# A change to a kernel

A Trainium2 kernel in raw Bass for eight cores. Each change is traced through the code before it is run; then its result is given, and at the end why.

## The inputs

From the reference program:

~~~python
D_MODEL = 1024
BATCH = 16
SEQ = 256
DEPTH = 1
DEC_BATCH = 8
DEC_SEQ = 2048
PAST_LEN = 256
GRID_W = 64
HEAD_DIM = 64
NA_HEADS = 8
NA_ROWS = 8
NA_COLS = 16
SWA_HEADS = 8
SWA_KV_HEADS = 2
SWA_GROUPS = SWA_HEADS // SWA_KV_HEADS
SWA_WINDOW = 128
BLOCK = 128
FFN_DIM = 2816
ROPE_BASE = 10000.0
EPS = 1e-6
NEG_INF = -1e30
N_MOD = 9
NA_WIDTH = NA_HEADS * HEAD_DIM
SWA_Q_WIDTH = SWA_HEADS * HEAD_DIM
SWA_KV_WIDTH = SWA_KV_HEADS * HEAD_DIM
IN_SPLITS = (NA_WIDTH, 2 * NA_WIDTH, 3 * NA_WIDTH,
             3 * NA_WIDTH + SWA_Q_WIDTH,
             3 * NA_WIDTH + SWA_Q_WIDTH + SWA_KV_WIDTH,
             3 * NA_WIDTH + SWA_Q_WIDTH + 2 * SWA_KV_WIDTH)
IN_COLS = IN_SPLITS[-1] + 2 * D_MODEL
def setup_inputs(seed: int = 0) -> dict:
    key = jax.random.key(seed)
    ks = jax.random.split(key, 32)
    nrm = lambda k, shape, s: jax.random.normal(k, shape, jnp.float32) * s
    D, F = D_MODEL, FFN_DIM
    return {
        "x_prompt": nrm(ks[0], (BATCH, SEQ, D), 1.0),
        "x_sample": nrm(ks[1], (DEC_BATCH, DEC_SEQ, D), 1.0),
        "cache_na_k": nrm(ks[2], (DEC_BATCH, DEPTH, PAST_LEN, NA_HEADS, HEAD_DIM), 1.0),
        "cache_na_v": nrm(ks[3], (DEC_BATCH, DEPTH, PAST_LEN, NA_HEADS, HEAD_DIM), 1.0),
        "cache_swa_k": nrm(ks[4], (DEC_BATCH, DEPTH, PAST_LEN, SWA_KV_HEADS, HEAD_DIM), 1.0),
        "cache_swa_v": nrm(ks[5], (DEC_BATCH, DEPTH, PAST_LEN, SWA_KV_HEADS, HEAD_DIM), 1.0),
        "c": nrm(ks[6], (DEC_BATCH, D), 1.0),
        "c_ctx": nrm(ks[7], (D,), 1.0),
        "w_ada": nrm(ks[8], (DEPTH, D, N_MOD * D), 0.5 * D ** -0.5),
        "b_ada": nrm(ks[9], (DEPTH, N_MOD * D), 0.01),
        "norm_ffn1": 1.0 + nrm(ks[10], (DEPTH, D), 0.01),
        "ffn1_w_gate": nrm(ks[11], (DEPTH, D, F), D ** -0.5),
        "ffn1_w_up": nrm(ks[12], (DEPTH, D, F), D ** -0.5),
        "ffn1_w_down": nrm(ks[13], (DEPTH, F, D), F ** -0.5),
        "norm_mix": 1.0 + nrm(ks[14], (DEPTH, D), 0.01),
        "w_in": nrm(ks[15], (DEPTH, D, IN_COLS), D ** -0.5),
        "na_rel_bias": nrm(ks[16], (DEPTH, NA_HEADS, 2 * NA_ROWS - 1, 2 * NA_COLS - 1), 0.1),
        "swa_sink": nrm(ks[17], (DEPTH, SWA_HEADS), 0.5),
        "w_branch_na": nrm(ks[18], (DEPTH, NA_WIDTH, D), NA_WIDTH ** -0.5),
        "w_branch_swa": nrm(ks[19], (DEPTH, SWA_Q_WIDTH, D), SWA_Q_WIDTH ** -0.5),
        "w_out": nrm(ks[20], (DEPTH, D, D), D ** -0.5),
        "norm_ffn2": 1.0 + nrm(ks[21], (DEPTH, D), 0.01),
        "ffn2_w_gate": nrm(ks[22], (DEPTH, D, F), D ** -0.5),
        "ffn2_w_up": nrm(ks[23], (DEPTH, D, F), D ** -0.5),
        "ffn2_w_down": nrm(ks[24], (DEPTH, F, D), F ** -0.5),
        "norm_final": 1.0 + nrm(ks[25], (D,), 0.01),
    }
~~~

## The kernel

This version passes the check below. Parts that the changes do not touch are left out, as marked.

~~~python
import numpy as np
from contextlib import ExitStack
import concourse.bass as bass
import concourse.mybir as mybir
from concourse.bass_utils import run_bass_kernel_spmd
F32 = mybir.dt.float32
BF16 = mybir.dt.bfloat16
AF = mybir.ActivationFunctionType
ALU = mybir.AluOpType
D = 1024
FF = 2816
NCH = 8
NF = 22
T = 2560
TS = 2048
TILE = 512
NT = 5
EPS = 1e-6
NEG = -30000.0
G = 2
NG = NF // G
LOOK = 3
SLOTS = (0, 2, 6)
HOME = (4, 0, 1, 2, 3)
ADDED = [(1, 0), (1, 1), (1, 2)] + [(2, t) for t in range(1, 5)] + [(3, t) for t in range(4)]
COLS = ((0, 24), (9, 31), (25, 31), (41, 23))
SEGS = (("n01", 0, 8, (0, 1), 0), ("n23", 0, 8, (2, 3), 0), ("t01", 0, 8, (0, 1), 1), ("t23", 0, 8, (2, 3), 1),
        ("b01", 0, 8, (0, 1), 2), ("b23", 0, 8, (2, 3), 2), ("above", 8, 4, (0, 1, 2, 3), 0), ("below", -3, 3, (0, 1, 2, 3), 0))
SEG_N = {s[0]: s[2] * sum(COLS[b][1] for b in s[3]) for s in SEGS}
SEG_AT = {}
for _s in SEGS:
    SEG_AT[_s[0]] = sum(SEG_N[n] for n in SEG_AT)
BIAS_N = sum(SEG_N.values()) + 1
class Use:
    def __init__(self, b, need, full, done):
        self.b, self.need, self.full, self.done = b, need, full, done
        self.step = None
class Banks:
    def __init__(self):
        self.freed, self.filled, self.turn = [0] * 8, [0] * 8, {}
    def take(self, b, readers=1):
        u = Use(b, self.freed[b], self.filled[b] + 1, self.freed[b] + readers)
        self.freed[b] += readers
        self.filled[b] += 1
        return u
    def ring(self, name, ids, readers=1):
        i = self.turn.get(name, 0)
        self.turn[name] = i + 1
        return self.take(ids[i % len(ids)], readers)
class Step:
    def __init__(self, br, c, kind, t, n, **more):
        self.br, self.c, self.kind, self.t, self.n = br, c, kind, t, n
        self.m = more.get("m", 0)
        self.g, self.row0, self.seg = more.get("g", 0), more.get("row0", 0), more.get("seg")
        self.parts = more.get("parts", ())
        self.first = self.final = False
        self.no = self.bias_no = self.unit = None
        self.slot, self.prev = 0, None
def steps_of(br, c):
    out = []
    for t in range(4):
        own = [Step(br, c, "ctx", t, TILE, m=m) for m in range(2)]
        if br == 0:
            pre = "t" if t == 0 else "b" if t == 3 else "n"
            for half in ("01", "23"):
                own.append(Step(br, c, "na", t, SEG_N[pre + half], g=t, row0=0, seg=pre + half))
            if t > 0:
                own.append(Step(br, c, "na", t, SEG_N["above"], g=t - 1, row0=0, seg="above"))
            if t < 3:
                own.append(Step(br, c, "na", t, SEG_N["below"], g=t + 1, row0=5, seg="below"))
        else:
            for m, pair in enumerate(((4 * t + 1, 4 * t - 1), (4 * t + 2, 4 * t + 4), (4 * t, 4 * t + 3))):
                parts = [(mb, max(4 * t, mb - 1), min(4 * t + 3, mb + 1)) for mb in pair if 0 <= mb < 16]
                own.append(Step(br, c, "band", t, sum(128 * (n1 - n0 + 1) for _, n0, n1 in parts), parts=parts, m=m))
        own.insert(3, own.pop(1))
        own[0].first = own[-1].final = True
        out += own
    own = [Step(br, c, "pr", 4, TILE, m=m) for m in range(2)]
    own[0].first = own[-1].final = True
    return out + own
def build():
    nc = bass.Bass("TRN2", target_bir_lowering=False)
    def din(name, shape):
        return nc.dram_tensor(name, shape, F32, kind="ExternalInput").ap()
    def dout(name, shape):
        return nc.dram_tensor(name, shape, F32, kind="ExternalOutput").ap()
# ... lines 87 to 110 left out
    scrX = nc.dram_tensor("scrX", [NT, 128, 4096], F32).ap()
    B = Banks()
    u_ada, u_st, u_pj, gu, dn, u_mg, u_wo = {}, {}, {}, {}, {}, {}, {}
    plan = []
    def ada(piece):
        u_ada[piece] = B.take(7)
        plan.append(("ada", piece))
        if piece >= 4 and piece + 3 < 18:
            plan.append(("ld_ada", piece + 3))
    def norm(n, t):
        u_st[n, t] = B.take(7)
        plan.append(("st", n, t))
    def proj(*key):
        readers = 2 if key in stores else 1
        u_pj[key] = B.ring("pj", range(6), readers)
        plan.append(("pj",) + key)
    def down(ph, g, t, dc):
        dn[ph, g, t, dc] = B.ring("dn", (4, 5, 6))
        plan.append(("dn", ph, g, t, dc))
        if t == 4 and dc == 7 and g + 2 < NG:
            plan.append(("ld_d", ph, g + 2))
    def squares(n, t, cs=range(NCH)):
        plan.append(("sq", n, t, cs))
    def scale(n, t, cs=range(NCH)):
        plan.append(("nm", n, t, cs))
    def out_proj(t, sq=None, nm=None):
        for dc in range(NCH):
            u_wo[t, dc] = B.ring("gu", range(4))
            plan.append(("wo", t, dc))
            if nm:
                scale(*nm, range(dc, dc + 1))
            at0 = 0 if sq in ADDED else 2
            if sq and dc in (at0, at0 + 2):
                squares(*sq, range(2 * (dc - at0), 2 * (dc - at0) + 4))
        if sq:
            norm(*sq)
    stores = {}
    for blk in range(16, 20):
        stores["vn", 0, blk] = len(stores)
    for c in range(4):
        stores["kn", c, 4] = len(stores)
    stores["vs", 0, 4] = len(stores)
    stores["ks", 0, 4] = len(stores)
    FIRST = [(g, t) for t in range(NT) for g in range(2)]
    MIDDLE = [(g, t) for g in range(2, NG - 2) for t in range(NT)]
    LAST = ([(9, 0), (9, 1), (10, 0), (9, 2), (10, 1), (9, 3), (10, 2), (9, 4), (10, 3), (10, 4)],
            [(9, 0), (9, 1), (10, 0), (10, 1), (9, 2), (10, 2), (9, 3), (10, 3), (9, 4), (10, 4)])
    SQ = {0: {(0, 1): (0, 2), (1, 1): (0, 3), (1, 2): (0, 4), (10, 1): (1, 0), (10, 2): (1, 1), (10, 3): (1, 2)},
          2: {(1, 0): (2, 2), (1, 1): (2, 3), (1, 2): (2, 4), (9, 2): (3, 0), (9, 3): (3, 1), (9, 4): (3, 2), (10, 4): (3, 3)}}
    NM = {0: {(1, 1): (0, 2), (0, 2): (0, 3, 0), (1, 2): (0, 3, 4), (0, 3): (0, 4, 0), (1, 3): (0, 4, 4), (9, 3): (1, 0, 0), (10, 2): (1, 0, 4), (9, 4): (1, 1, 0),
              (10, 3): (1, 1, 4), (10, 4): (1, 2)},
          2: {(0, 0): (2, 1), (0, 1): (2, 2, 0), (1, 1): (2, 2, 4), (0, 3): (2, 4, 0), (1, 3): (2, 4, 4), (10, 2): (3, 0, 0),
              (9, 3): (3, 0, 4), (10, 3): (3, 1, 0), (9, 4): (3, 1, 4), (10, 4): (3, 2)}}
    fsteps, fno = [], {}
    def feed_forward(ph):
        pend = []
        order = FIRST + MIDDLE + LAST[ph // 2]
        for k, (g, t) in enumerate(order):
            fno[ph, g, t] = len(fsteps)
            fsteps.append((ph, g, t))
            first = ph == 0 and g < 2 and t == 0
            sq, nm = SQ[ph].get((g, t)), NM[ph].get((g, t))
            soon = SQ[ph].get(order[k + 1]) if k + 1 < len(order) else None
            todo = []
            if not first:
                todo = [(*key, dc) for key in pend for dc in range(NCH)]
                pend = []
            if ph == 0 and (g, t) == (0, 1):
                pend = [todo[8][:2]]
                todo = todo[:8]
            if ph == 2 and (g, t) in ((0, 1), (0, 2)):
                out_proj(t + 2, nm=(2, 3) if t == 2 else None)
            for q in range(4):
                j, what = q // 2, ("gate", "up")[q % 2]
                gu[ph, g, t, j, what] = B.ring("gu", range(4))
                plan.append((what, ph, g, t, j))
                if q == 3 and t == 4 and g + 2 < NG:
                    plan.append(("ld_gu", ph, g + 2))
                if ph == 0 and (g, t, q) == (0, 1, 0):
                    for piece in (4, 5):
                        ada(piece)
                if ph == 0 and g > 0 and q == 3 and (t == 1 or (t == 3 and g in (2, 4))):
                    ada(6 + len([1 for p in u_ada if p >= 6]))
                if sq and sq not in ADDED and q < 2:
                    squares(*sq, range(4 * q, 4 * q + 4))
                if sq in ADDED and q == 0:
                    squares(*sq, range(6, 8))
                if soon in ADDED and q > 0:
                    squares(*soon, range(2 * q - 2, 2 * q))
                if sq and q == 3:
                    norm(*sq)
                if (ph, g, t) == (0, 1, 0) and q == 1:
                    norm(0, 1)
                if nm and len(nm) == 3:
                    scale(*nm[:2], range(nm[2] + q, nm[2] + q + 1))
                n = len(todo) // 4
                for i, (g1, t1, dc) in enumerate(todo[n * q:n * q + n]):
                    down(ph, g1, t1, dc)
                    if nm and len(nm) == 2 and i < 2:
                        scale(*nm, range(2 * q + i, 2 * q + i + 1))
                if nm and not todo:
                    scale(*nm, range(2 * q, 2 * q + 2))
                if (ph, g, t) == (0, 1, 0) and q >= 2:
                    scale(0, 1, range(4 * q - 8, 4 * q - 4))
            if (ph, g, t) == (0, 0, 0):
                squares(0, 1)
            pend.append((g, t))
        if ph == 0:
            squares(1, 3)
        for dc in range(NCH):
            down(ph, *pend[0], dc)
    for piece in range(4):
        plan.append(("ld_ada", piece))
    plan += [("ld_gu", 0, 0), ("ld_gu", 0, 1), ("ld_d", 0, 0), ("ld_ada", 4), ("ld_ada", 5), ("ld_d", 0, 1), ("ld_ada", 6)]
    squares(0, 0)
    norm(0, 0)
    for piece in range(4):
        ada(piece)
    scale(0, 0)
    feed_forward(0)
    plan.append(("mixers",))
    for t in range(NT):
        if t == 1:
            squares(1, 4)
        for b in range(4):
            proj("vn", 0, 4 * t + b)
            if t < 2 and b == 1:
                norm(1, 3 + t)
            if t == 0 and b >= 2:
                scale(1, 3, range(4 * b - 8, 4 * b - 4))
            if t == 2 and b < 2:
                scale(1, 4, range(4 * b, 4 * b + 4))
        proj("qn", 0, t)
        proj("kn", 0, t)
    before_att = list(B.freed)
    steps, units, biased, steps_end, ended = [], [], [], {}, []
    slots = {"turn": 0, 0: None, 1: None, 2: None}
    def slot(user):
        i = slots["turn"] % 3
        slots["turn"] += 1
        before, slots[i] = slots[i], user
        return SLOTS[i], before
    def fillers(keys):
        uses = []
        b, before = slot(uses)
        for j, key in enumerate(keys):
            u = B.take(b + j, 2 if key in stores else 1)
            u.step = before if isinstance(before, Step) else None
            u_pj[key] = u
            uses.append(u)
            plan.append(("pj",) + key)
    for br in range(2):
        if br == 1:
            for t in range(NT):
                fillers([("ks", 0, t), ("qs", 0, t)])
        queue = [s for c in range(4) for s in steps_of(br, c)]
        for i in range(len(queue) + LOOK):
            if i < len(queue):
                s = queue[i]
                s.no = len(steps)
                steps.append(s)
                if s.kind in ("na", "band"):
                    s.bias_no = len(biased)
                    biased.append(s)
                if s.first:
                    units.append(s)
                s.unit = len(units) - 1
                s.slot, s.prev = slot(s)
                steps_end[br, s.c] = len(steps)
                plan.append(("S", s))
            if ended:
                plan.append(("div", ended.pop(0)))
            if i >= LOOK:
                s = queue[i - LOOK]
                if s.first:
                    if br == 0:
                        fillers([("qn", s.c + 1, s.t), ("kn", s.c + 1, s.t)] if s.c < 3 else [("vs", 0, s.t)])
                    elif s.c < 3:
                        fillers([("qs", s.c + 1, s.t)])
                plan.append(("PV", s))
                if s.final:
                    ended.append(s)
        plan.append(("div", ended.pop(0)))
    for dc in range(NCH):
        for t in range(NT):
            u_mg[dc, t] = [B.ring("mg", range(4)) for _ in range(4)]
            plan.append(("mg", dc, t))
    plan += [("ld_gu", 2, 0), ("ld_gu", 2, 1), ("ld_d", 2, 0), ("ld_d", 2, 1)]
    out_proj(0)
    out_proj(1, sq=(2, 0))
    out_proj(2, sq=(2, 1), nm=(2, 0))
    feed_forward(2)
    squares(3, 4)
    scale(3, 3)
    norm(3, 4)
    scale(3, 4)
    ropes = [(p[1], p[2], p[3]) for p in plan if p[0] == "pj" and p[1] in ("qs", "ks") and p[3] < 4]
    rope_no = {r: i for i, r in enumerate(ropes)}
    def cs_load(n):
        return n // 2 if n < 8 else n - 4
    with ExitStack() as st:
        def sem(name):
            return st.enter_context(nc.semaphore(name))
        ps_full = [sem(f"ps_full{i}") for i in range(8)]
        ps_free = [sem(f"ps_free{i}") for i in range(8)]
        d_prm, d_band = sem("d_prm"), sem("d_band")
        d_x = [sem(f"d_x{i}") for i in range(NT)]
        d_ada = [sem(f"d_ada{i}") for i in range(4)]
        d_wg = [sem(f"d_wg{i}") for i in range(2)]
        d_wd = [sem(f"d_wd{i}") for i in range(2)]
        d_spill = [sem(f"d_spill{i}") for i in range(NT)]
        d_xt2 = [sem(f"d_xt2_{i}") for i in range(NT)]
        d_wvn, d_wqn, d_wsk, d_wvs = [sem(n) for n in ("d_wvn", "d_wks", "d_wqs", "d_wvs")]
        d_wqk = [sem(f"d_wqk{i}") for i in range(4)]
        d_bias = [sem(f"d_bias{i}") for i in range(2)]
        d_ck, d_cv, d_wo = sem("d_ck"), sem("d_cv"), sem("d_wo")
        d_cs = [sem(f"d_cs{i}") for i in range(2)]
        d_mg = [sem(f"d_mg{i}") for i in range(2)]
        d_kv = [sem(f"d_kv{i}") for i in range(2)]
        d_dup = [sem(f"d_dup{i}") for i in range(NT)]
        d_y = sem("d_y")
        v_set, v_sc, a_sct, a_es = [sem(n) for n in ("v_set", "v_sc", "a_sct", "a_es")]
        d_st = [sem(f"d_st{i}") for i in range(4)]
        sq_full, sq_free, sq_add = sem("sq_full"), sem("sq_free"), sem("sq_add")
        rs_exp, tm_full, h_done, fin_norm = sem("rs_exp"), sem("tm_full"), sem("h_done"), sem("fin_norm")
        s_full, l_full, p_full, p_free = sem("s_full"), sem("l_full"), sem("p_full"), sem("p_free")
        o_full, o_ev, o_ln, o_rec, y_done = [sem(n) for n in ("o_full", "o_ev", "o_ln", "o_rec", "y_done")]
        r_dve, r_mul, r_done = sem("r_dve"), sem("r_mul"), sem("r_done")
        m_done, m_sg = sem("m_done"), sem("m_sg")
        ps = st.enter_context(nc.psum_tensor("ps", [128, 8, 512], F32))
        banks = [ps[:, i, :] for i in range(8)]
        sizes = {F32: 4, BF16: 2}
        BASE = 16512
        at = [BASE]
        def put(name, shape, dt, offset=None):
            size = sizes[dt] * int(np.prod(shape[1:]))
            if offset is None:
                offset = at[0]
                at[0] += -(-size // 32) * 32
            assert offset + size <= 229344, (name, offset + size)
            return nc.alloc_sbuf_tensor_at(name, shape, dt, offset=offset)
        hT = put("hT", [128, NCH, T], BF16)
        W0 = at[0]
        wslot = [put(f"wslot{i}", [128, 6144], BF16) for i in range(2)]
        ones_b = put("ones_b", [128, 128], BF16)
        one64 = put("one64", [128, 64], BF16)
        scal = put("scal", [128, 3, 3, NCH, 2], F32)
        prm = put("prm", [128, 124], F32)
        modT = put("modT", [128, 72, 2], F32)
        scT = put("scT", [128, NCH, 2], BF16)
        es = put("es", [128, 4], F32)
        sqb = put("sqb", [128, NCH, 512], BF16)
        rstd = put("rstd", [128, 3, 512], F32)
        ada3 = put("ada3", [128, 4096], BF16, at[0])
        tmpn = put("tmpn", [128, 4, 512], F32)
        R0 = at[0]
        badaT = prm[:, 0:72]
        gains = prm[:, 72:96].rearrange("p (i c) -> p i c", i=3)
        gfin = prm[:, 96:104]
        sinks = prm[:, 120:124]
        condT = prm[:, 104:120].rearrange("p (k c) -> p c k", k=2)
        xT = put("xT", [128, NT, NCH, TILE], F32, R0)
        actb = [put(f"actb{i}", [128, 2, 512], BF16, R0 + 81920 + 2048 * i) for i in range(3)]
        sgb = [put(f"sgb{i}", [128, 512], F32, R0 + 88064 + 2048 * i) for i in range(2)]
        adas = [put(f"adas{i}", [128, 4096], BF16, R0 + 92160 + 8192 * i) for i in range(3)]
        ssum = put("ssum", [128, 512], F32, R0 + 116736)
        w_vn = put("w_vn", [128, NCH, 512], BF16, R0 + 65536)
        w_qk = [put(f"w_qk{i}", [128, NCH, 256], BF16, (R0 + 73728, W0, W0 + 20480)[i]) for i in range(3)]
        w_qs = put("w_qs", [128, NCH, 512], BF16, W0 + 4096)
        w_ks = put("w_ks", [128, NCH, 128], BF16, W0 + 12288)
        w_vs = put("w_vs", [128, NCH, 128], BF16, W0 + 16384)
        w_g = [put(f"w_g{i}", [128, 3072], BF16, W0 + (18432, 0)[i]) for i in range(2)]
        yT = put("yT", [128, NCH, T], BF16, R0)
        bias = [put(f"bias{i}", [128, 2, BIAS_N], BF16, R0 + (40960, 25600)[i]) for i in range(2)]
        qn = [put(f"qn{i}", [128, T], BF16, R0 + (81920, 56320)[i]) for i in range(2)]
        kn = [put(f"kn{i}", [128, T], BF16, R0 + (87040, 61440)[i]) for i in range(2)]
        osb = put("osb", [128, 2, 2, 512], F32, R0 + 66560)
        kvst = [rstd[:, 2, :], put("kvst", [128, 512], F32, R0 + 74752)[:]]
        vst = [put(f"vst{i}", [128, 512], F32, R0 + (56320, 58368, 20480, 22528)[i]) for i in range(4)]
        band = put("band", [128, 3, TILE], BF16, R0 + 110592)
        ropet = put("ropet", [128, 4, 512], F32, R0 + 102400)
        vn = put("vn", [128, 20, 512], BF16, R0 + 92160)
        cvn = put("cvn", [128, 2, 512], BF16, R0 + 116736)
        ckn = put("ckn", [128, 4, 256], BF16, R0 + 118784)
        cks = put("cks", [128, 2, 256], BF16, R0 + 113664)
        cvs = put("cvs", [128, 2, 128], BF16, R0 + 114688)
        vs = put("vs", [128, 20, 128], BF16, R0 + 40960)
        csT = put("csT", [128, 2, 2, TILE], F32, R0 + 81920)
        ks = put("ks", [128, 2, T], BF16, R0 + 92160)
        qs = [put(f"qs{i}", [128, T], BF16, R0 + (56320, 61440)[i]) for i in range(2)]
        mT = [put(f"mT{t}", [128, NCH, TILE], BF16, R0 + (81920, 40960, 49152, 57344, 108544)[t]) for t in range(NT)]
        wo = put("wo", [128, NCH, D], BF16, R0 + 92160)
        def tsl(t):
            return slice(t * TILE, (t + 1) * TILE)
        def kind(t):
            return 0 if t < 4 else 1
        def ffn_w(slot):
            w = wslot[slot]
            return (w[:, 0:2048].rearrange("p (c n) -> p c n", c=8), w[:, 2048:4096].rearrange("p (c n) -> p c n", c=8),
                    w[:, 4096:6144].rearrange("p (j n) -> p j n", j=G))
        def w_qk_of(c):
            return w_qk[(0, 1, 2, 1)[c]]
        def ada_w(piece):
            return ada3[:] if piece == 3 else adas[(piece - 1) % 3 if piece >= 4 else piece][:]
        def d_ada_of(piece):
            return d_ada[3] if piece == 3 else d_ada[(piece - 1) % 3 if piece >= 4 else piece]
        def adds(n, t):
            return 7 * (ADDED.index((n, t)) + 1)
        def products(i):
            return len([n for n in range(i) if divmod(n, NT) not in ADDED])
        ADA_LOADS = {p: 16 if p <= 3 else 16 * ((p - 4) // 3 + 2) for p in range(18)}
        def ffn_loads(ph, g):
            return 16 * (g // 2 + 1 + (0 if ph == 0 else (NG + 1 - g % 2) // 2))
        def grid(ap):
            return ap.rearrange("p (r c) -> p r c", c=64)
        def rects(s):
            out, off = [], 0
            _, _, nr, bs, _ = [g for g in SEGS if g[0] == s.seg][0]
            for b in bs:
                c0, ncol = COLS[b]
                out.append((b, off, nr * ncol, slice(s.row0, s.row0 + nr), slice(c0, c0 + ncol)))
                off += nr * ncol
            return out
        def s_banks(s):
            return ps[:, s.slot:s.slot + 2, 0:s.n]
        def p_tile(s):
            return sqb[:, 2 * (s.no % 4):2 * (s.no % 4) + 2, 0:s.n]
        def l_tile(s):
            return tmpn[:, 2 * (s.bias_no % 2):2 * (s.bias_no % 2) + 2, 0:s.n]
        def values(s, hh, blk):
            at0 = 128 * s.c + 64 * hh if s.br == 0 else 64 * (s.c // 2)
            if s.kind == "ctx":
                return (cvn if s.br == 0 else cvs)[:, s.m, at0:at0 + 64]
            return (vn if s.br == 0 else vs)[:, blk, at0:at0 + 64]
        def pair_keys(s, at0, n):
            if s.br == 0:
                return [kn[s.c % 2][:, at0:at0 + n]] * 2
            return [ks[:, (s.c // 2 + hh) % 2, at0:at0 + n] for hh in range(2)]
        def pe(e):
            def step_read(s):
                if s.kind in ("na", "band"):
                    e.wait_ge(l_full, s.bias_no + 1)
                else:
                    e.wait_ge(p_full, s.no + 1)
            def fill(u, pairs):
                if u.step:
                    step_read(u.step)
                if u.need:
                    e.wait_ge(ps_free[u.b], u.need)
                n = len(pairs)
                for i, (out, lhs, rhs) in enumerate(pairs):
                    mm = e.matmul(out, lhs, rhs, start=(i == 0), stop=(i == n - 1))
                mm.then_inc(ps_full[u.b], 1)
            for p in plan:
# ... lines 465 to 526 left out
                elif what == "pj":
# ... lines 528 to 539 left out
                    elif name in ("qn", "kn"):
# ... lines 541 to 543 left out
                        fill(u, [(banks[u.b], w_qk_of(i)[:, k, at0:at0 + 128], hT[:, k, tsl(t)]) for k in range(NCH)])
                    elif name in ("qs", "ks"):
                        if t == 0 and i == 0:
                            e.wait_ge(d_wqn if name == "ks" else d_wsk, 16)
                        wv = w_qs if name == "qs" else w_ks
                        fill(u, [(banks[u.b], wv[:, k, i * 128:(i + 1) * 128], hT[:, k, tsl(t)]) for k in range(NCH)])
                    else:
# ... lines 551 to 561 left out
                elif what == "S":
# ... lines 563 to 573 left out
                    if s.first:
                        if s.br == 0:
                            for name, t in (("qn", s.t), ("kn", min(s.t + 1, 3) if s.t < 4 else 4)):
                                u = u_pj[name, s.c, t]
                                e.wait_ge(ps_free[u.b], u.done)
                        else:
                            if s.t < 4:
                                e.wait_ge(r_done, rope_no["qs", s.c, s.t] + 1)
                                e.wait_ge(r_done, rope_no["ks", 0, min(s.t + 1, 3)] + 1)
                            else:
                                for u in (u_pj["qs", s.c, 4], u_pj["ks", 0, 4]):
                                    e.wait_ge(ps_free[u.b], u.done)
                            if s.c == 0:
                                for t in (0, 1) if s.t == 0 else (min(s.t + 1, 3),) if s.t < 4 else (4,):
                                    e.wait_ge(d_dup[t], 32)
                    q = (qn if s.br == 0 else qs)[s.c % 2]
                    todo = []
                    if s.kind == "ctx":
                        kk = ckn[:, s.c, s.m * 128:(s.m + 1) * 128] if s.br == 0 else cks[:, s.c // 2, s.m * 128:(s.m + 1) * 128]
                        todo.append((0, TILE, [kk, kk], q[:, tsl(s.t)]))
                    elif s.kind == "pr":
# ... lines 595 to 613 left out
                elif what == "PV":
                    s = p[1]
                    if s.first:
# ... lines 617 to 620 left out
                        else:
                            e.wait_ge(o_ev, s.unit)
                        if s.br == 0 and s.c == 0:
                            u = u_pj["vn", 0, min(4 * s.t + 7, 15) if s.t < 4 else 19]
                            v = u_pj["vn", 0, min(4 * s.t + 6, 14) if s.t < 4 else 18]
                            e.wait_ge(ps_free[u.b], u.done)
                            e.wait_ge(ps_free[v.b], v.done)
                        if s.br == 1 and s.c == 0 and s.t == 0:
                            u = u_pj["vs", 0, 4]
                            e.wait_ge(ps_free[u.b], u.done)
# ... lines 631 to 679 left out
        def act(e):
# ... lines 681 to 698 left out
            for p in plan:
# ... lines 700 to 776 left out
                elif what == "div":
# ... lines 778 to 784 left out
                    e.wait_ge(o_ev, n + 1)
                    add = 0.0 if s.br == 0 else es[:, s.c:s.c + 1]
                    e.activation(rstd[:, n % 2, :], osb[:, n % 2, 1, :], AF.Ln, bias=add, scale=1.0).then_inc(o_ln, 1)
                    e.wait_ge(o_ln, n + 1)
# ... lines 789 to 798 left out
        def dve(e):
            def shift_scale(ph, piece):
                u = u_ada[piece]
                e.wait_ge(ps_free[u.b], u.done)
                e.scalar_tensor_tensor(scal[:, ph, 0, :, :], modT[:, (3 * ph + 1) * 8:(3 * ph + 2) * 8, :], 1.0,
                                       gains[:, ph, :].unsqueeze(2).to_broadcast([128, 8, 2]), ALU.add, ALU.mult)
                e.tensor_copy(scal[:, ph, 1, :, :], modT[:, 3 * ph * 8:(3 * ph + 1) * 8, :]).then_inc(v_sc, 1)
            def gate(ph, piece):
                u = u_ada[piece]
                e.wait_ge(ps_free[u.b], u.done)
                e.tensor_scalar(scal[:, ph, 2, :, :], modT[:, (3 * ph + 2) * 8:(3 * ph + 3) * 8, :],
                                0.5 if ph != 1 else 1.0, None, ALU.mult).then_inc(v_sc, 1)
# ... lines 811 to 813 left out
            for p in plan:
# ... lines 815 to 875 left out
                elif what == "pj":
# ... lines 877 to 901 left out
                    else:
                        dst = qs[i % 2][:, tsl(t)] if name == "qs" else ks[:, i, tsl(t)]
                        if (name, i, t) == ("ks", 0, 0):
                            e.wait_ge(o_full, steps[steps_end[0, 3] - 1].unit + 1)
                        if name == "qs" and i >= 2 and t == 0:
                            e.wait_ge(o_full, steps[steps_end[1, i - 2] - 1].unit + 1)
                        if t == 4:
# ... lines 909 to 918 left out
                                        ).then_inc(ps_free[u.b], 1)
                elif what == "S" and p[1].kind in ("na", "band"):
                    s = p[1]
                    k = s.bias_no
                    if s.kind == "band":
                        if s.c == 0 and s.t == 0:
                            e.wait_ge(d_band, 16)
                        table = band[:, s.m, 0:s.n].unsqueeze(1).to_broadcast([128, 2, s.n])
                    else:
                        if s.seg == "t01":
                            e.wait_ge(d_bias[s.c % 2], 16 * (s.c // 2 + 1))
                        table = bias[s.c % 2][:, :, SEG_AT[s.seg]:SEG_AT[s.seg] + s.n]
                    e.wait_ge(s_full, s.no + 1)
                    if k >= 2:
                        e.wait_ge(p_full, biased[k - 2].no + 1)
                    e.scalar_tensor_tensor(l_tile(s), s_banks(s), 0.125, table, ALU.mult, ALU.add).then_inc(l_full, 1)
                elif what == "PV" and p[1].final:
                    s = p[1]
                    n = s.unit
                    if n == 0:
                        e.wait_ge(d_spill[4], 16)
                    if n >= 2:
                        e.wait_ge(y_done, n - 1)
                    e.wait_ge(o_full, n + 1)
                    e.tensor_copy(osb[:, n % 2], ps[:, 4:6, :]).then_inc(o_ev, 1)
                elif what == "mg":
                    dc, t = p[1:]
                    n = dc * NT + t
                    bg1, bg2, bb1, bb2 = u_mg[dc, t]
                    if n == 0:
                        e.wait_ge(y_done, len(units))
                        for i in range(2):
                            e.wait_ge(d_kv[i], 16 * ((len(stores) - 3 - i) // 2))
                    for ug, ub, i in ((bg1, bb1, 0), (bg2, bb2, 2)):
                        e.wait_ge(ps_free[ug.b], ug.done)
                        e.wait_ge(ps_full[ub.b], ub.full)
                        e.tensor_tensor(tmpn[:, i + n % 2, :], banks[ub.b], tmpn[:, i + n % 2, :], ALU.mult
                                        ).then_inc(ps_free[ub.b], 1)
                    e.wait_ge(ps_free[bb1.b], bb1.done)
                    e.wait_ge(ps_free[bb2.b], bb2.done)
                    e.tensor_tensor(mT[t][:, dc, :], tmpn[:, n % 2, :], tmpn[:, 2 + n % 2, :], ALU.add).then_inc(m_done, 1)
                elif what == "wo":
                    t, dc = p[1:]
                    if dc == 0:
                        e.wait_ge(d_xt2[t], 16)
                    u = u_wo[t, dc]
                    e.wait_ge(ps_full[u.b], u.full)
                    e.scalar_tensor_tensor(xT[:, HOME[t], dc, :], banks[u.b], scal[:, 1, 2, dc, kind(t):kind(t) + 1],
                                           xT[:, HOME[t], dc, :], ALU.mult, ALU.add).then_inc(ps_free[u.b], 1)
        def pool(e):
            def ada_load(piece):
                if piece >= 4:
                    u = u_ada[piece - 4 if piece <= 6 else piece - 3]
                    e.wait_ge(ps_full[u.b], u.full)
                e.dma_start(out=ada_w(piece), in_=w_ada[piece]).then_inc(d_ada_of(piece), 16)
            def ffn_load(part, ph, g):
                if g >= 2:
                    u = gu[ph, g - 2, 4, 1, "up"] if part == "ld_gu" else dn[ph, g - 2, 4, 7]
                    e.wait_ge(ps_full[u.b], u.full)
                elif ph == 2:
                    u = u_mg[7, 4][3]
                    e.wait_ge(ps_full[u.b], u.full)
                cols, d = (slice(0, 4096), d_wg) if part == "ld_gu" else (slice(4096, 6144), d_wd)
                e.dma_start(out=wslot[g % 2][:, cols], in_=(f1w if ph == 0 else f2w)[g][:, cols]).then_inc(d[g % 2], 16)
            def qk_load(c):
                e.dma_start(out=w_qk_of(c)[:].rearrange("p k n -> p (k n)"), in_=wqk_na[c]).then_inc(d_wqk[c], 16)
            def bias_load(c):
                e.dma_start(out=bias[c % 2][:].rearrange("p h n -> p (h n)"), in_=bias_in[c]).then_inc(d_bias[c % 2], 16)
            def mg_load(dc):
                if dc >= 2:
                    u = u_mg[dc - 2, 4][3]
                    e.wait_ge(ps_full[u.b], u.full)
                e.dma_start(out=w_g[dc % 2][:], in_=w_mg[dc]).then_inc(d_mg[dc % 2], 16)
            def mixer_loads():
                u = u_ada[17]
                e.wait_ge(ps_full[u.b], u.full)
                e.wait_ge(sq_add, adds(1, 2))
                e.dma_start(out=ckn[:].rearrange("p c n -> p (c n)"), in_=ck_na).then_inc(d_ck, 16)
                e.dma_start(out=cvn[:].rearrange("p m n -> p (m n)"), in_=cv_na).then_inc(d_cv, 16)
                e.wait_ge(tm_full, (NT + 1) * NCH)
                e.wait_ge(d_spill[0], 16)
                e.dma_start(out=w_vn[:].rearrange("p k n -> p (k n)"), in_=wv_na).then_inc(d_wvn, 16)
                qk_load(0)
                u = dn[0, 10, 4, 7]
                e.wait_ge(ps_full[u.b], u.full)
                qk_load(1)
                e.wait_ge(tm_full, 2 * NT * NCH)
                for t in range(1, NT):
                    e.wait_ge(d_spill[t], 16)
                bias_load(0)
                e.dma_start(out=cks[:].rearrange("p c n -> p (c n)"), in_=ck_sw).then_inc(d_ck, 16)
                e.dma_start(out=cvs[:].rearrange("p m n -> p (m n)"), in_=cv_sw).then_inc(d_cv, 16)
                bias_load(1)
                qk_load(2)
            for p in plan:
                what = p[0]
                if what == "ld_ada":
                    ada_load(p[1])
                elif what in ("ld_gu", "ld_d"):
                    ffn_load(*p)
                elif what == "mixers":
                    mixer_loads()
                elif what == "sq" and p[1:3] in ADDED:
                    n, t, cs = p[1:]
                    for c in cs:
                        if c == 0:
                            continue
                        e.wait_ge(sq_full, (n * NT + t) * NCH + c + 1)
                        i = adds(n, t) - 7 + c
                        if i > 1:
                            e.wait_ge(sq_add, i - 1)
                        e.tensor_tensor(ssum[:] if c < 7 else sqb[:, 7, :], sqb[:, 0, :] if c == 1 else ssum[:], sqb[:, c, :],
                                        ALU.add).then_inc(sq_add, 1)
                elif what == "div":
                    s = p[1]
                    n = s.unit
                    e.wait_ge(o_rec, n + 1)
                    e.wait_ge(o_ev, n + 1)
                    dst, o, r = yT[:, 4 * s.br + s.c, tsl(s.t)], osb[:, n % 2, 0, :], rstd[:, n % 2, :]
                    if s.br == 0 and s.t < 4:
                        dst = dst.rearrange("p (r c b) -> p r b c", r=8, b=4)
                        o, r = [a.rearrange("p (r b c) -> p r b c", r=8, b=4) for a in (o, r)]
                    e.tensor_tensor(dst, o, r, ALU.mult).then_inc(y_done, 1)
                    if s.br == 0 and s.t == 4:
                        if s.c == 0:
                            qk_load(3)
                            e.dma_start(out=w_qs[:].rearrange("p k n -> p (k n)"), in_=wq_sw).then_inc(d_wsk, 16)
                            e.dma_start(out=w_ks[:].rearrange("p k n -> p (k n)"), in_=wk_sw).then_inc(d_wqn, 16)
                            e.dma_start(out=w_vs[:].rearrange("p k n -> p (k n)"), in_=wv_sw).then_inc(d_wvs, 16)
                        if s.c < 2:
                            bias_load(s.c + 2)
                        if s.c == 1:
                            mg_load(0)
                        if s.c == 3:
                            e.dma_start(out=band[:].rearrange("p m n -> p (m n)"), in_=c_band).then_inc(d_band, 16)
                    if s.br == 1 and s.t == 4 and s.c == 2:
                        mg_load(1)
                    if s.br == 1 and s.t == 4 and s.c == 3:
                        e.dma_start(out=wo[:].rearrange("p k n -> p (k n)"), in_=w_out).then_inc(d_wo, 16)
                elif what == "pj" and p[1] in ("qs", "ks") and p[3] < 4:
                    name, i, t = key = p[1:]
                    u, n = u_pj[key], rope_no[key]
                    dst = qs[i % 2][:, tsl(t)] if name == "qs" else ks[:, i, tsl(t)]
                    e.wait_ge(r_dve, n + 1)
                    e.tensor_tensor(ropet[:, 2 * (n % 2), :], ropet[:, 2 * (n % 2), :], csT[:, cs_load(n) % 2, 1, :], ALU.mult
                                    ).then_inc(r_mul, 1)
                    e.wait_ge(ps_free[u.b], u.done)
                    e.wait_ge(r_mul, n + 1)
                    e.tensor_tensor(dst, ropet[:, 2 * (n % 2), :], ropet[:, 2 * (n % 2) + 1, :], ALU.add).then_inc(r_done, 1)
                elif what == "mg" and p[2] == 4 and p[1] < 6:
                    mg_load(p[1] + 2)
        def sp(e):
            e.dma_start(out=prm[:], in_=prm_in).then_inc(d_prm, 16)
            def x_load(t):
                e.dma_start(out=xT[:, HOME[t]].rearrange("p c n -> p (c n)"), in_=x_fm[t]).then_inc(d_x[t], 16)
            x_load(0)
            e.wait_ge(d_ada[3], 16)
            x_load(1)
            e.wait_ge(d_wg[1], 16)
            x_load(2)
            e.wait_ge(d_ada[1], 32)
            x_load(3)
            x_load(4)
            for t in range(NT):
                u = dn[0, NG - 1, t, 7]
                e.wait_ge(ps_free[u.b], u.done)
                e.dma_start(out=scrX[t], in_=xT[:, HOME[t]].rearrange("p c n -> p (c n)")).then_inc(d_spill[t], 16)
            def store(key):
                u, n = u_pj[key], stores[key]
                e.wait_ge(ps_free[u.b], u.done)
                if key[0] == "vn":
                    e.dma_start(out=nv_na[n], in_=vst[n][:]).then_inc(d_st[n], 16)
                    return
                if key[0] == "kn":
                    dst, src = nk_na[key[1]], kvst[n % 2]
                elif key[0] == "vs":
                    dst = nv_sw.rearrange("(b p) n -> p b n", p=128)
                    src = kvst[n % 2].rearrange("p (b n) -> p b n", n=128)
                else:
                    dst, src = nk_sw, kvst[n % 2]
                e.dma_start(out=dst, in_=src).then_inc(d_kv[n % 2], 16)
            def load_cs(load):
                e.dma_start(out=csT[:, load % 2].rearrange("p j n -> p (j n)"), in_=c_cs[load % 4]).then_inc(d_cs[load % 2], 16)
            for blk in range(16, 20):
                store(("vn", 0, blk))
            for c in range(4):
                store(("kn", c, 4))
                if c == 3:
                    e.wait_ge(o_full, steps[steps_end[0, 2] - 1].unit + 1)
                    load_cs(0)
                    load_cs(1)
            def change_over(t):
                for lo, hi in ((0, 64), (64, 0)):
                    e.dma_start(out=ks[hi:hi + 64, 1, tsl(t)], in_=ks[lo:lo + 64, 0, tsl(t)]).then_inc(d_dup[t], 16)
            store(("vs", 0, 4))
            for n in range(len(ropes)):
                if n == 8:
                    store(("ks", 0, 4))
                    change_over(4)
                if ropes[n][0] == "ks":
                    e.wait_ge(r_done, n + 1)
                    change_over(ropes[n][2])
                load = cs_load(n) + 2
                if (n == len(ropes) - 1 or cs_load(n + 1) != cs_load(n)) and load < 16:
                    e.wait_ge(r_done, n + 1)
                    load_cs(load)
            for t in range(NT):
                if t == 0:
                    e.wait_ge(y_done, len(units))
                    e.wait_ge(d_kv[1], 16 * ((len(stores) - 4) // 2))
                else:
                    u = u_mg[7, 4][3] if t < 3 else u_wo[1 if t == 3 else 3, 7]
                    e.wait_ge(ps_full[u.b], u.full)
                e.dma_start(out=xT[:, HOME[t]].rearrange("p c n -> p (c n)"), in_=scrX[t]).then_inc(d_xt2[t], 16)
            for t in range(NT):
                k = 4 if t < 4 else 2
                for c in range(0, NCH, k):
                    e.wait_ge(fin_norm, 8 * t + c + k)
                    e.dma_start(out=y_fm[t, :, c * TILE:(c + k) * TILE],
                                in_=xT[:, HOME[t], c:c + k].rearrange("p c n -> p (c n)")).then_inc(d_y, 16)
            e.wait_ge(d_y, 16 * (2 * NT + 2))
            for d in d_st:
                e.wait_ge(d, 16)
            for i in range(2):
                e.wait_ge(d_kv[i], 16 * ((len(stores) - 3 - i) // 2))
        with nc.Block() as block:
            @block.tensor
            def _(e):
                pe(e)
            @block.scalar
            def _(e):
                act(e)
            @block.vector
            def _(e):
                dve(e)
            @block.gpsimd
            def _(e):
                pool(e)
            @block.sync
            def _(e):
                sp(e)
    return nc
ORDER = np.arange(TILE).reshape(8, 4, 16).transpose(0, 2, 1).reshape(-1)
def _consts():
    tok = np.arange(TS)
    row = (tok // 64).astype(np.float32)
    col = (tok % 64).astype(np.float32)
    freqs = np.power(np.float32(10000.0), -np.arange(16, dtype=np.float32) / np.float32(16)).astype(np.float32)
    cos = np.zeros((128, TS), np.float32)
    sin = np.zeros((128, TS), np.float32)
    for p in range(128):
        d = p % 64
        pos = row if d < 32 else col
        dd = d % 32
        ang = (pos * freqs[dd % 16]).astype(np.float32)
        cos[p] = np.cos(ang)
        sin[p] = np.sin(ang) * (-1.0 if dd < 16 else 1.0)
    tok = ORDER[:128]
    kj, qi = tok[:, None], tok[None, :]
    free, low, high = np.zeros((128, 128)), np.where(kj <= qi, 0.0, NEG), np.where(kj >= qi, 0.0, NEG)
    band = np.concatenate([low, free, high, high, low, free, high, low, free, high, low, free], axis=1).astype(np.float32)
    at = (np.arange(4)[:, None] * TILE + ORDER[None, :]).reshape(-1)
    cos, sin = cos[:, at], sin[:, at]
    cs = np.stack([cos.reshape(128, 4, TILE), sin.reshape(128, 4, TILE)], axis=2).transpose(1, 0, 2, 3)
    return dict(c_cs=np.ascontiguousarray(cs.reshape(4, 128, 1024)),
                c_band=np.ascontiguousarray(band))
def _bias_index():
    ri, ci = np.arange(128) // 16, np.arange(128) % 16
    dr, dc, ok = [], [], []
    for _, rho0, nr, bs, edge in SEGS:
        for b in bs:
            c0, ncol = COLS[b]
            rho = np.repeat(np.arange(rho0, rho0 + nr), ncol)[None, :]
            qc = np.tile(np.arange(c0, c0 + ncol), nr)[None, :]
# ... lines 1193 to 1204 left out
_NC_CACHE = {}
def kernel(**inputs):
    return _run(_prep(**inputs))
# ... lines 1208 to 1214 left out
    def ffn_blocks(wg, wu, wd):
        gate = f(wg)[0].reshape(8, 128, NG, 256).transpose(2, 1, 0, 3).reshape(NG, 128, 2048)
        up = f(wu)[0].reshape(8, 128, NG, 256).transpose(2, 1, 0, 3).reshape(NG, 128, 2048)
        down = f(wd)[0].reshape(NG, 2, 128, D).transpose(0, 2, 1, 3).reshape(NG, 128, 2048)
        return tight(np.concatenate([gate, up, down], axis=2))
    def rows(w, k=8):
        return w.reshape(k, 128, -1).transpose(1, 0, 2)
# ... lines 1222 to 1263 left out
def _run(in_maps):
# ... lines 1265 to 1267 left out
    R = res.results
# ... lines 1269 to 1278 left out
    def gather(name):
        out = np.stack([own[name][i // 2][(i % 2) * 256:(i % 2 + 1) * 256] for i in range(16)], axis=0)
        return np.ascontiguousarray(out[:, None].astype(np.float32))
# ... lines 1282 to 1284 left out
~~~

## The check

Each version is built for the chip and then run in the instruction-level simulator with its race detector on. The run must end, and the outputs must be finite and agree with the reference within bounds. A version can fail by a data race, a semaphore race, a deadlock, NaN or inf, wrong values, a read of memory that it has not written, or a refusal by the build. The simulator fills memory that was never written with NaN and refuses most reads of bytes that still belong to an earlier tile.

## Change 1, to the kernel above

~~~diff
--- before.py
+++ after.py
@@ -262,7 +262,8 @@
     for br in range(2):
         if br == 1:
             for t in range(NT):
-                fillers([("ks", 0, t), ("qs", 0, t)])
+                fillers([("ks", 0, t), ("qs", 0, t)] if t < 3 else [("ks", 0, t)])
+            ahead = [("qs", c, t) for c in range(4) for t in range(NT)][3:]
         queue = [s for c in range(4) for s in steps_of(br, c)]
         for i in range(len(queue) + LOOK):
             if i < len(queue):
@@ -285,8 +286,8 @@
                 if s.first:
                     if br == 0:
                         fillers([("qn", s.c + 1, s.t), ("kn", s.c + 1, s.t)] if s.c < 3 else [("vs", 0, s.t)])
-                    elif s.c < 3:
-                        fillers([("qs", s.c + 1, s.t)])
+                    elif ahead:
+                        fillers([ahead.pop(0)])
                 plan.append(("PV", s))
                 if s.final:
                     ended.append(s)
~~~

### Trace

1. Hunks in order.
 - Hunk 1: for br 1, the `fillers` calls for t = 3 and 4 carry only `ks`, so they take one bank of a slot instead of two. `ahead` lists the remaining 17 `qs` keys from ("qs", 0, 3) on.
 - Hunk 2: the first PV of each br 1 unit pops one key, where it had emitted qs(c+1, t). This moves fills from `w_qs`, writes to `qs[0/1]`, slot turns, and the banks of slots 0, 2 and 6.

2. New schedule by hand. Number the br 1 units k = 5c + t, from 0 to 19. Key k + 3 is popped at unit k. Unit 0 emits qs(0,3), unit 1 qs(0,4), unit 2 qs(1,0). A middle one is unit 7, which emits qs(2,0). Unit 14 emits qs(3,2), unit 15 qs(3,3), and unit 16 qs(3,4), the last. Formerly qs(3,4) came out at unit 14.

3. Does each fill precede its S in the plan? The fill for unit j comes LOOK = 3 steps after S of unit j-3 begins. Units have 5 steps, or 2 for "pr", so three units span at least 12 steps. Qs(0,3) comes at i = 3, and S of unit 3 at i = 15. The PE wait on `r_done` or `ps_free` therefore always follows its producer.

4. Do the rope numbers shift? The list becomes ks0, qs0, ks1, qs1, ks2, qs2, ks3 (n = 6), qs3 (n = 7), then qs(1,0) as n = 8. The t = 4 keys are not counted. The order is unchanged, so `cs_load` still picks the right table. SP reaches `if n == 8` after `r_done` 8. That needs only qs(0,3), emitted at i = 3, so `change_over(4)` arrives before unit 4 needs `d_dup[4]`. No cycle appears here.

5. Do the one-key fillers leave a second bank unguarded? Call the slots of t = 0, 1, 2 X, Y, Z. Then ks03 takes X's first bank and ks04 takes Y's. Steps 0, 1, 2 take Z, X, Y. X's second bank held qs00, and the first S waits `r_done, rope_no["qs", s.c, s.t] + 1`, which pool reaches only after that bank's `ps_free`. Y's second bank held qs01 (n = 3). DVE reads it before ks04 in plan order, and the Trainium skill's PSUM page calls the VectorE queue strict FIFO. The handling of `s.prev` lies in left-out lines, so this is not counted as a fault.

6. Is `qs[i % 2]` overwritten too early? The write of qs(2,0) waits `o_full` for `steps_end[1, 0] - 1`, which is unit 4 of br 1. It is emitted at unit 7. This closes.

7. Who else owns the `w_qs` bytes while the last fills run? `w_qs` is put at W0 + 4096 and takes 8 × 512 × 2 = 8192 bytes, up to W0 + 12288. `w_g[1]` is put at W0 + 0 and takes 3072 × 2 = 6144 bytes. They share W0 + 4096 to W0 + 6144, exactly k = 0 and k = 1 of `w_qs`.

8. When is `w_g[1]` loaded? Pool runs `if s.br == 1 and s.t == 4 and s.c == 2: mg_load(1)` at div of unit 14. Inside `mg_load`, `if dc >= 2` is false, so it adds no wait. Pool has waited only for `o_rec` and `o_ev` of unit 14.
 - Div of unit 14 stands in the plan one iteration after its final PV, ahead of that iteration's filler.
 - That filler is at unit 15's first PV: qs(3,3). Qs(3,4) follows at unit 16.
 - Formerly qs(3,4) preceded PV of unit 14, so `o_full` and `o_ev` of unit 14 covered every read of `w_qs`.

9. Does anything order the late fills against that DMA? Both read `wv[:, k, i * 128:(i + 1) * 128]` with i = 3. At k = 0 that is bytes W0 + 4864 to W0 + 5120, and at k = 1 W0 + 5888 to W0 + 6144, both inside the DMA's range. PE waits in `fill` for `u.step` and `ps_free`. The `qs` branch waits for a weight DMA only when `t == 0 and i == 0`. None of this names `d_mg[1]`, and pool does not wait for `ps_full` of these fills. The matmul reads and the DMA write are unordered on every schedule.

10. Remaining places: `csT`, `ropet` and `wo` reuse follows the div of unit 19 or `y_done` of all units. The last rope, qs(3,3), precedes S of unit 18. These close.

11. Forecast: the fills of qs(3,3) and qs(3,4) race with the load of `w_g[1]` over 2048 bytes per partition of `w_qs`. Wrong queries for head pair 3 would be the consequence, but the race detector should meet the unordered access first.

Verdict before the run: it fails with a data race (chance of passing: 3 in 100).

### Result

The version failed with a data race.

~~~text
RaceCondition: Single-core race (core 0)
WRITE(w_g1_75) without proper synchronization with prior op READ(w_qs_71) which is PE instruction #5970, but this WRITE is only synchronized with PE instructions through #5969. The current op is SDMA packets on SWDGE queue 0 (qPoolDynamic) engines 0,1,2,3,4,5,6,7,8,9,10,11,12,13,14,15 (#58 on engine 0).
Prior Instruction I-7595 :  PE Matmult out=[dt.float32@ps_set+3072:[[4096, 128], [1, 512]]] in=[dt.bfloat16@hT_43_set+1536:[[20480, 128], [1, 512]], dt.bfloat16@w_qs_71_set+384:[[4096, 128], [1, 128]]] start_tensor_calc=True stop_tensor_calc=False tile_size=(128, 128) tile_position=(0, 0) 
Current Instruction I-20475 :  PL DMACopy out=[dt.bfloat16@w_g1_75_set:[[3072, 128], [1, 3072]]] in=[dt.float32@w_mg_set+393216:[[3072, 128], [1, 3072]]] queue=qPoolDynamic mode=Copy oob_is_err=True cce_op=AluOpType.bypass single_packet=False ant_dge_precooked=False  update:S[d_mg1]+=16
~~~

## Trying a fix

Steps 7 to 9 found this fault. The READ of w_qs at element 384, into ps+3072 (bank 6), is the k = 0 matmul of qs(3,3), PE #5970. The WRITE of w_g1 is mg_load(1), ordered only through #5969. The load must follow qs(3,4) too, so it moves to the div of unit 16.

~~~diff
--- before.py
+++ after.py
@@ -1053,5 +1053,5 @@
                         if s.c == 3:
                             e.dma_start(out=band[:].rearrange("p m n -> p (m n)"), in_=c_band).then_inc(d_band, 16)
-                    if s.br == 1 and s.t == 4 and s.c == 2:
+                    if s.br == 1 and s.t == 1 and s.c == 3:
                         mg_load(1)
                     if s.br == 1 and s.t == 4 and s.c == 3:
~~~

PE fills qs(3,4) before the PVs of unit 16. Pool's wait on o_ev for that unit follows DVE's o_full wait, so every w_qs read precedes the load. No wait is added, and d_mg[1] keeps its count and its load order. The merge starts after unit 19. The remaining risk is a later fault in left-out lines; the early bank reuse of step 5 had already run when the race appeared. Chance of passing: 90 in 100.

The patched version passed the check.

The pass confirms that div of unit 16 follows both late fills, and no semaphore total changed; no run was made on a chip. The patch cures the fault and keeps all of change 1. It gives up the chance to load `w_g[1]` during the two units before that div. The load could instead stay at the div of unit 14 with a wait on `ps_full` of qs(3,4) in front of it, but that wait would hold pool's later work until the fill ends, and no run tested it.

## Why change 1 failed

A load must be ordered after the last read of the old data in the bytes that it overwrites. Here `w_g[1]` lies over k = 0 and k = 1 of `w_qs`, and `mg_load` has no wait of its own for dc below 2. Before the change, qs(3,4) preceded PV of unit 14, so `o_full`, passed on through `o_ev`, covered it.

A chip has no order there either and could read `w_mg` values as query weights, most likely in qs(3,4), which comes later (not run).

The trace in hindsight. The forecast of the trace was right, and by the true cause. Steps 7 to 9 decided it: the aliased bytes, the place of `mg_load(1)`, and the missing wait.

Step 11 is false in one figure: "over 2048 bytes per partition of `w_qs`". That is the whole overlap of the two buffers. By step 9's own ranges, W0 + 4864 to 5120 and W0 + 5888 to 6144, the late fills read 512 of those bytes per partition.

Step 5 rested on left-out lines for `s.prev`, and said so. The failing run stopped at the race; the patched version, which keeps the same fillers, passed, so the check found no fault at the places of steps 4, 5, 6 and 10. The trace named no second fault.

To carry over. When a change moves reads of a weight buffer later in the plan, look up every buffer placed over the same bytes and check that its load is still ordered after the last read of the bytes that they share.
